# A change to a kernel

A Trainium2 kernel in raw Bass. Each change is traced through the code before it is run; then its result is given, and at the end why.

## The inputs

From the reference program:

~~~python
D_MODEL = 2048
BATCH = 1
SEQ = 256
DEPTH = 1
MIX_WIDTH = D_MODEL
ATTN_WIDTH = MIX_WIDTH // 2
SSM_WIDTH = MIX_WIDTH - ATTN_WIDTH
ATTN_HEAD_DIM = 128
ATTN_HEADS = ATTN_WIDTH // ATTN_HEAD_DIM
MOBA_BLOCK = 256
MOBA_TOPK = 3
Q_CHUNK = 32
SSM_HEAD_DIM = 64
SSM_HEADS = SSM_WIDTH // SSM_HEAD_DIM
SSM_GROUPS = 2
SSM_HEADS_PER_GROUP = SSM_HEADS // SSM_GROUPS
SSM_STATE = 128
SSM_CONV = 4
SSD_CHUNK = 128
XBC_WIDTH = SSM_WIDTH + 2 * SSM_GROUPS * SSM_STATE
IN_COLS = 3 * ATTN_WIDTH + SSM_WIDTH + XBC_WIDTH + SSM_HEADS
SPLIT_POINTS = (ATTN_WIDTH, 2 * ATTN_WIDTH, 3 * ATTN_WIDTH,
                3 * ATTN_WIDTH + SSM_WIDTH, 3 * ATTN_WIDTH + SSM_WIDTH + XBC_WIDTH)
D_FF = 5632
FFN_CONV = 3
EPS = 1e-6
ATTN_WIDTH_2 = D_MODEL // 2
HEAD_DIM_ATTN = 128
N_HEADS_ATTN = ATTN_WIDTH_2 // HEAD_DIM_ATTN
DILATION_PATTERNS = ((128, 1), (512, 4), (2048, 16))
RET_WIDTH = D_MODEL // 2
N_HEADS_RET = 4
RET_V_DIM = RET_WIDTH // N_HEADS_RET
RET_CHUNK = 128
def setup_inputs(seed=0):
    out = dict(first_inputs(seed))
    for name, value in second_inputs(seed + 1).items():
        if name != "x":
            out[name + "_2"] = value
    return out
def setup_inputs(seed=0):
    import zlib
    import numpy as np
    out = dict(_drawn_inputs(seed))
    spreads = {}
    factors = {'norm1_w': 2.876,
     'q_norm_w': 8.0,
     'k_norm_w': 8.0,
     'ssm_conv_b': 3.1,
     'ssm_norm_w': 4.646,
     'norm2_w': 4.511,
     'ffn_conv_b': 4.483,
     'norm_gain_2': 8.0,
     'b_ada_2': 4.977,
     'ret_decay_logit_f_2': 21.984,
     'final_gain_2': 23.03,
     'ret_decay_logit_b_2': 26.032}
    for name, (base, spread) in spreads.items():
        noise = np.random.default_rng([zlib.crc32(name.encode()), seed]).standard_normal(out[name].shape)
        drawn = base * np.exp(spread * noise) if base else spread * noise
        out[name] = __import__('jax').numpy.asarray(drawn.astype(out[name].dtype))
    for name, factor in factors.items():
        out[name] = (out[name] * factor).astype(out[name].dtype)
    return out
~~~

## The kernel

This version passes the check below. Parts that the changes do not touch are left out, as marked.

~~~python
from contextlib import ExitStack
import concourse.bass as bass
from concourse import mybir
F32 = mybir.dt.float32
F32R = mybir.dt.float32r
ALU = mybir.AluOpType
ACT = mybir.ActivationFunctionType
AX_X = mybir.AxisListType.X
P = 128
S = 256
D = 2048
DT = D // P
EPS = 1e-6
# ... lines 14 to 17 left out
FF_GROUPS = FF_TILES // 4
RET_HEADS = 4
RAW = 8
SPLIT = 4
LEAD = 4
B_IN, B_OUT, B_FF = 0, 11, 15
B_IN2 = B_FF + 3 * FF_GROUPS
B_OUT2 = B_IN2 + 14
BLOCKS = B_OUT2 + 4
G_IN, G_OUT, G_FF = 0, 11, 15
G_IN2 = G_FF + 6 * FF_GROUPS
G_OUT2 = G_IN2 + 14
IN_SLOTS, IN2_SLOTS = 8 * 11, 8 * 14
# ... lines 31 to 35 left out
NAT_SHIFT = 48
# ... lines 37 to 39 left out
             + [(2, k) for k in range(8)] + [(3, k) for k in range(8)])
def shifted(blk):
    if not isinstance(blk, int):
        return 0
    return NAT_SHIFT if blk - B_IN in NAT or blk - B_IN2 in NAT2 else 0
def head_tile(low, high, h):
# ... lines 46 to 52 stand in the diff
AT, _n = {}, 0
for _k, _w in COLS.items():
    AT[_k] = _n
    _n += _w
N_PARAMS = _n
ADA_TILES = 3 * D // P
ADA_STEP = 4
ADA_FIRST = ADA_TILES - ADA_STEP * (FF_GROUPS - 1)
def build(nc, xT, weights, w_dt, w_ada, c_rows, params, const1, const2, rows, outT):
    ctx = ExitStack()
    with ctx:
        at = [(nc.sbuf_base + 127) // 128 * 128]
        def place(name, shape, dtype=F32, offset=None):
# ... lines 66 to 68 left out
            if offset is None:
# ... lines 70 to 75 left out
        X, _ = place("X", [P, DT, S])
        raw, _ = place("raw", [P, RAW, 1024])
        whi, _ = place("whi", [P, SPLIT, 1024 + 64], F32R)
        wlo, _ = place("wlo", [P, SPLIT, 1024 + 64], F32R)
        at[0] += 192
        gh, _ = place("gh", [P, DT, S], F32R)
        at[0] += 0
        gl, _ = place("gl", [P, DT, S], F32R)
# ... lines 84 to 86 left out
        rb, _ = place("rb", [P, S])
        small, _ = place("small", [P, 512])
        modT, _ = place("modT", [P, 48])
        ones, ident, tri, ident32 = cst[:, 0:P], cst[:, P:2 * P], cst[:, 2 * P:3 * P], cst[:, 3 * P:]
# ... lines 91 to 104 left out
        HRT, _ = place("HRT", [P, 2, S], offset=o1)
        assert e <= area
        ACUM, _ = place("ACUM", [SSM_HEADS, 3, P], offset=area + 1024 * Q0)
# ... lines 108 to 126 left out
        TH, _ = place("TH", [P, 8, S], offset=area)
# ... lines 128 to 136 left out
        SQX4, _ = place("SQX4", [P, 2, 4, S], offset=ada_at)
        PS = ctx.enter_context(nc.psum_tensor("PS", [P, 8, 512], F32))
        def col(name, i=0, n=1):
            return prm[:, AT[name] + i:AT[name] + i + n]
        own = PS[:, 4:8, 0:S]
        rcol = small[:, 228:232].rearrange("p (k c) -> p k c", k=2)
        SQUARES, SUMS = (0, 4, 8, 15), (0, 3, 6, 7)
# ... lines 144 to 149 stand in the diff
        def seen(h, c):
            flat = SB1[:, h % 2, :, :].rearrange("p c d -> p (c d)")
            return flat[:, P:3 * P] if c else flat[:, 0:P]
        qk_norm = small[:, 272:273]
        def q_col(h, c):
            return small[:, 256 + 8 * (h // 4) + 4 * c + h % 4:257 + 8 * (h // 4) + 4 * c + h % 4]
# ... lines 156 to 164 left out
        s_lo = sem("s_lo")
        s_used = sem("s_used")
        s_warm = sem("s_warm")
        s_evac = sem("s_evac")
        s_gh, s_gl = sem("s_gh"), sem("s_gl")
        s_mask, s_wdt, s_c2, s_out = sem("s_mask"), sem("s_wdt"), sem("s_c2"), sem("s_out")
        s_ready = sem("s_ready")
        s_sq, s_sum, s_ss, s_root, s_rb = (sem("s_sq"), sem("s_sum"), sem("s_ss"), sem("s_root"), sem("s_rb"))
# ... lines 173 to 193 left out
        s_h, s_fin = sem("s_h"), sem("s_fin")
# ... lines 195 to 200 left out
        s_tile, s_part = sem("s_tile"), sem("s_part")
        s_fold, s_own, s_near, s_far = sem("s_fold"), sem("s_own"), sem("s_near"), sem("s_far")
        s_rcol, s_icol, s_spread, s_gain = sem("s_rcol"), sem("s_icol"), sem("s_spread"), sem("s_gain")
        s_copy, s_pool = sem("s_copy"), sem("s_pool")
        block = ctx.enter_context(nc.Block())
        @block.sync
        def _(sp):
            for j in range(RAW):
                if j < len(X_PARTS):
                    part = slice(*X_PARTS[j])
                    sp.dma_start(X[:, part, :], xT[:, part, :]).then_inc(s_x[j], 16)
                sp.dma_start(raw[:, j, :], weights[j, :, :]).then_inc(s_raw[j], 16)
            with sp.Fori(1, BLOCKS) as i:
                for j in range(RAW):
# ... lines 215 to 228 stand in the diff
            pool.dma_start(rows, ACUM[:, :, :].rearrange("p k l -> p (k l)")).then_inc(s_rows, 16)
            pool.wait_ge(s_rows, 16)
            pool.dma_start(EM[:, :, :, :].rearrange("p h k l -> p (h k l)"),
                           rows.rearrange("h l -> (h l)").unsqueeze(0).to_broadcast([P, SSM_HEADS * 3 * P])
                           ).then_inc(s_r, 16)
# ... lines 234 to 236 left out
            for b in range(2):
                pool.dma_start(ada_w[:, b, :], w_ada[b, :, :]).then_inc(s_adaw[b], 16)
            with pool.Fori(1, ADA_TILES // 2) as i:
                for b in range(2):
                    pool.wait_ge(s_ada, i * 2 + (b - 1))
# ... lines 242 to 250 stand in the diff
            def link(ins):
                links[0] += 1
                ins.then_inc(s_act, 1)
                act.wait_ge(s_act, links[0])
            def split(blk, j):
                blk, j = blk + j // RAW, j % RAW
                act.wait_ge(s_raw[j], blk * 16 + 16)
                act.wait_ge(s_used, blk * RAW + j + 1)
                first = shifted(blk)
                act.activation(whi[:, j % SPLIT, first:first + 1024], raw[:, j, :], ACT.Copy).then_inc(s_hi, 1)
# ... lines 261 to 263 left out
            def squares(k, c, buf):
                if k == 3 and c == 2:
                    act.activation(small[:, 241:242], col("eps"), ACT.Sqrt).then_inc(s_warm, 1)
                if k == 2 and c == 3:
                    act.wait_ge(s_al, FF_GROUPS)
                elif c >= 2 and k:
                    act.wait_ge(s_sum, SUMS[k] + c - 1)
                if c < 3 or k < 2:
# ... lines 272 to 284 stand in the diff
            def column_root(k):
                act.wait_ge(s_ss, k + 1)
                act.activation(rcol[:, k - 2, :], PS[:, 2 * late_par[k - 2], 0:2], ACT.Sqrt, bias=col("eps"),
                               scale=1.0 / D).then_inc(s_rcol, 1)
            def scaled_hi(name, first, end):
                for t in range(first, end):
                    act.activation(gh[:, t, :], X[:, t, :], ACT.Copy, scale=col(name, t)).then_inc(s_gh, 1)
            act.dma_start(prm[:, 0:DT], params[:, 0:DT]).then_inc(s_prm, 16)
            act.wait_ge(s_prm, 16)
            act.activation(small[:, 240:241], prm[:, 0:1], ACT.Copy).then_inc(s_warm, 1)
            for u in range(DT // 2):
# ... lines 296 to 298 left out
                for t in (2 * u, 2 * u + 1):
                    act.activation(gh[:, t, :], X[:, t, :], ACT.Copy, scale=col("norm1", t)).then_inc(s_gh, 1)
# ... lines 301 to 311 left out
            def ssm_base(g, t):
                act.wait_ge(s_evac, G_IN + g + 3)
# ... lines 314 to 316 left out
                act.activation(conv_acc[:, t, :], U[:, 4 * g + t, 3:3 + S], ACT.Identity,
                               bias=col("ssm_conv", w), scale=col("ssm_conv", w + 4)).then_inc(s_base, 1)
# ... lines 319 to 321 left out
            def gate_silu(buf, at, evac, signal):
                act.wait_ge(s_evac, evac)
                act.activation(buf[:, at:at + 4, :], buf[:, at:at + 4, :], ACT.Silu).then_inc(signal, 1)
            def head_squares(b, k):
# ... lines 326 to 329 left out
                act.wait_ge(s_evac, (G_IN + 9 if b else G_IN + 7) + 2)
                first = (Q1 if b else Q0) + 4 * k
                act.activation(HSQ[:, :, k, :], QKVZ[:, first:first + 4, :], ACT.Square).then_inc(s_nsq, 1)
            def head_root(b):
# ... lines 334 to 336 left out
                act.activation(HRT[:, :, :], PS[:, 7, :].rearrange("p (c d) -> p c d", c=2), ACT.Sqrt,
                               bias=col("eps"), scale=1.0 / P).then_inc(s_nrt, 1)
            def attention(step, h, layer):
                H = layer * HEADS + h
                SB, PTS = (SB2, PTS2) if layer else (SB1, PTS1)
# ... lines 342 to 492 left out
            first, last = 1, FF_GROUPS - 1
# ... lines 494 to 497 left out
            for d in range(4):
# ... lines 499 to 503 left out
                if d < 3:
                    act.wait_ge(s_evac, G_IN2 - 4 + d + 3)
                squares(2, d, SQX2)
                if d == 2:
                    act.activation(small[:, 241:242], col("eps"), ACT.Sqrt).then_inc(s_warm, 1)
            column_root(2)
            for t in range(DT):
                act.wait_ge(s_h, t + 1)
                act.activation(gh[:, t, :], TH[:, t % 8, :], ACT.Identity, bias=modT[:, t:t + 1]).then_inc(s_gh, 1)
# ... lines 513 to 515 left out
            def slot2(n):
                if n in (16, 17):
                    gate_silu(QB, ZA2 + 4 * (n - 16), G_IN2 + 2 + 2, s_zs)
                if n in (32, 33):
                    gate_silu(QB, ZR2 + 4 * (n - 32), G_IN2 + 4 + 2, s_zs)
                if n in (36, 38, 40, 42):
                    r = (n - 36) // 2
                    if r == 0:
                        act.wait_ge(s_c2, 16)
                    else:
                        act.wait_ge(s_dm, r)
                    for k in range(2):
                        act.activation(E12[:, k, :, :], c2[:, 2 + k, :, :], ACT.Exp,
                                       scale=small[:, 248 + 4 * k + r:249 + 4 * k + r]).then_inc(s_de, 1)
                for r in range(RET_HEADS):
                    step = n - (RET0 + 2 * r)
                    if step == 3:
                        act.wait_ge(s_or, r + 1)
                        if r >= 2:
                            act.wait_ge(s_rsum, r - 1)
                        act.activation(SQR[:, r % 2, :, :], PTS2[:, r % 2, :, :], ACT.Square
                                       ).then_inc(s_rsq, 1)
                    if step == 6:
                        act.wait_ge(s_rsum, r + 1)
                        act.activation(VS2[:, r % 2, :, :], PS[:, 7, 0:S].rearrange("p (c d) -> p c d", c=2), ACT.Sqrt,
                                       bias=col("eps"), scale=1.0 / S).then_inc(s_rrt, 1)
                if 0 <= n - (IN2_SLOTS - 8) < 6:
                    act.wait_ge(s_ry, 2 * RET_HEADS)
                    act.wait_ge(s_gated, 4)
                    converted(n - (IN2_SLOTS - 8), QB, ZR2, ZA2)
                attention_slot(n, ATT2, 0, 4, 1)
                attention_slot(n, ATT3, 4, 4, 1)
            for n in range(IN2_SLOTS):
                if n >= len(TURNS) - 2:
                    split(B_IN2, LEAD + n)
                if n % 8 == 7:
                    g = n // 8
                    act.wait_ge(s_used, 8 * B_IN2 + n + 1 + SPLIT)
                    act.activation(QB[:, 4 * g:4 * g + 4, :], acc_tiles((G_IN2 + g) % 2), ACT.Copy).then_inc(s_evac, 1)
                slot2(n)
            for s in range(32):
# ... lines 557 to 573 stand in the diff
            def link(ins):
                links[0] += 1
                ins.then_inc(s_dve, 1)
                dve.wait_ge(s_dve, links[0])
            def split(blk, j):
                blk, j = blk + j // RAW, j % RAW
                dve.wait_ge(s_hi, blk * RAW + j + 1)
                first = shifted(blk)
                dve.tensor_tensor(wlo[:, j % SPLIT, first:first + 1024], raw[:, j, :],
                                  whi[:, j % SPLIT, first:first + 1024].bitcast(F32), ALU.subtract).then_inc(s_lo, 1)
# ... lines 584 to 586 left out
            def finished(last, grp):
                dve.wait_ge(s_used, last + 1 + SPLIT)
                dve.wait_ge(s_evac, grp + 2)
            def add_to_x(last, grp, par, first):
                finished(last, grp)
                x = X[:, first:first + 4, :]
                dve.tensor_tensor(x, acc_tiles(par), x, ALU.add).then_inc(s_evac, 1)
            def scaled_lo(base, name, first, end):
                for t in range(first, end):
                    dve.wait_ge(s_gh, base + t + 1)
                    dve.scalar_tensor_tensor(gl[:, t, :], X[:, t, :], col(name, t), gh[:, t, :].bitcast(F32),
                                             ALU.mult, ALU.subtract).then_inc(s_gl, 1)
            def sum_chunk(k, c, buf):
                dve.wait_ge(s_sq, SQUARES[k] + c + 1)
                if c > 1:
                    dve.wait_ge(s_sum, SUMS[k] + c - 1)
                dve.tensor_tensor(buf[:, 0, :, :], buf[:, 0, :, :], buf[:, 1 if k else c, :, :], ALU.add).then_inc(s_sum, 1)
            def fold(k, c, buf):
                dve.wait_ge(s_sum, SUMS[k] + c)
                link(dve.tensor_tensor(buf[:, 0, 0:2, :], buf[:, 0, 0:2, :], buf[:, 0, 2:4, :], ALU.add))
                dve.tensor_tensor(buf[:, 0, 0, :], buf[:, 0, 0, :], buf[:, 0, 1, :], ALU.add).then_inc(s_fold, 1)
            def near(k, t, buf, count):
                dve.wait_ge(s_sq, SQUARES[k] + 4 + t)
# ... lines 610 to 619 stand in the diff
            dve.sem_inc(s_evac, 2)
            dve.memset(VS1[:, 0, :, :], 0.0).then_inc(s_zero, 1)
            dve.wait_ge(s_prm, 16)
            for u in range(DT // 2):
                for t in (2 * u, 2 * u + 1):
                    dve.wait_ge(s_gh, t + 1)
                    dve.scalar_tensor_tensor(gl[:, t, :], X[:, t, :], col("norm1", t), gh[:, t, :].bitcast(F32),
# ... lines 627 to 630 left out
            def ssm_evac(g):
                finished(8 * (B_IN + g) + 7, G_IN + g)
                dve.wait_ge(s_rb, 1)
                dve.tensor_tensor(U[:, 4 * g:4 * g + 4, 3:3 + S], acc_tiles((G_IN + g) % 2),
                                  rb[:, :].unsqueeze(1).to_broadcast([P, 4, S]), ALU.mult).then_inc(s_evac, 1)
            def ssm_taps(g, t):
                w = 5 * (4 * g + t)
                dve.wait_ge(s_base, 4 * g + t + 1)
                for k in range(3):
                    if k:
                        dve.wait_ge(s_tap, 12 * g + 3 * t + k)
                    dve.scalar_tensor_tensor(conv_acc[:, t, :], U[:, 4 * g + t, 2 - k:2 - k + S],
                                             col("ssm_conv", w + 3 - k), conv_acc[:, t, :], ALU.mult, ALU.add
                                             ).then_inc(s_tap, 1)
            def land(g):
                finished(8 * (B_IN + g) + 7, G_IN + g)
                if g in NAT:
# ... lines 648 to 652 left out
                    ins.then_inc(s_evac, 1)
                    return
                dve.tensor_tensor(QKVZ[:, 4 * (g - 3):4 * (g - 3) + 4, :], acc_tiles((G_IN + g) % 2),
                                  rb[:, :].unsqueeze(1).to_broadcast([P, 4, S]), ALU.mult).then_inc(s_evac, 1)
            W = [DTW[:, k, :] for k in range(6)]
            def dt_steps(n):
                if n == 6:
                    dve.memset(W[0][:, :], 0.0).then_inc(s_ready, 1)
                if n == 10:
                    dve.wait_ge(s_dtp, 1)
                    dve.tensor_tensor(DTG[:, :], PS[:, 5, 0:S], rb[:, :], ALU.mult).then_inc(s_dtg, 1)
# ... lines 664 to 670 left out
                if n == 14:
                    dve.wait_ge(s_spe, 1)
                    dve.tensor_scalar(W[3], W[2], 1.0, None, ALU.add).then_inc(s_sp, 1)
# ... lines 674 to 762 left out
            def attention(step, h, layer):
                H = layer * HEADS + h
                SB = SB2 if layer else SB1
# ... lines 766 to 1024 left out
            for t in range(DT + 1):
# ... lines 1026 to 1030 left out
                if t:
                    k = t - 1
                    dve.wait_ge(s_gh, 2 * DT + 6 + k + 1)
                    dve.scalar_tensor_tensor(gl[:, k, :], TH[:, k % 8, :], modT[:, k:k + 1], gh[:, k, :].bitcast(F32),
                                             ALU.add, ALU.subtract).then_inc(s_gl, 1)
                    if k in TURNS:
                        split(B_IN2 - 1, LEAD + 6 + TURNS.index(k))
            def decays(r):
# ... lines 1039 to 1045 left out
                dve.tensor_tensor(DM[:, r, :, :], E12[:, 0, :, :], E12[:, 1, :, :], ALU.add).then_inc(s_dm, 1)
# ... lines 1047 to 1067 left out
            def slot2(n):
                if n in (36, 38, 40, 42):
                    decays((n - 36) // 2)
                for r in range(RET_HEADS):
                    step = n - (RET0 + 2 * r)
                    if step == 0:
                        decayed(r)
                    if step == 2:
                        retained(r)
                    if step == 3:
                        dve.wait_ge(s_rsq, r + 1)
                        both = SQR[:, r % 2, :, :]
                        dve.tensor_tensor(both[:, 0, :], both[:, 0, :], both[:, 1, :], ALU.add).then_inc(s_rf, 1)
                    if step == 6:
                        gated(r)
                if 0 <= n - (IN2_SLOTS - 8) < 6:
                    converted(n - (IN2_SLOTS - 8), 3 * DT + 6, QB, ZR2, ZA2)
                attention_slot(n, ATT2, 0, 4, 1)
                attention_slot(n, ATT3, 4, 4, 1)
            for n in range(IN2_SLOTS):
                if n >= len(TURNS) - 2:
                    split(B_IN2, LEAD + n)
                slot2(n)
            for s in range(32):
# ... lines 1092 to 1128 stand in the diff
                for half in range(2):
                    kt = tiles[half]
                    if ready is not None:
                        pe.wait_ge(s_gl, ready(kt))
                    for t in range(4):
                        w = slice(512 * half + P * t, 512 * half + P * t + P)
                        pe.matmul(out[:, t, :], whi[:, b, w], hi[:, kt, :], start=first and half == 0 and (apart or t % 2 == 0),
                                  stop=False, skip_group_check=True)
                        pe.matmul(out[:, t, :], whi[:, b, w], lo[:, kt, :], start=False, stop=False,
                                  skip_group_check=True)
                        mm = pe.matmul(out[:, t, :], wlo[:, b, w], hi[:, kt, :], start=False, stop=last and half == 1,
                                       skip_group_check=True)
                mm.then_inc(s_used, 1)
            def product_first(n, out):
                pe.wait_ge(s_hi, n + 1)
                for kt in (2 * n, 2 * n + 1):
                    for x, signal in ((gh, s_gh), (gl, s_gl)):
                        pe.wait_ge(signal, kt + 1)
                        for t in range(4):
                            at = 512 * (kt % 2) + P * t
                            pe.matmul(out[:, t, :], whi[:, n, at:at + P], x[:, kt, :],
                                      start=kt == 0 and x is gh and t % 2 == 0, stop=False, skip_group_check=True)
                pe.wait_ge(s_lo, n + 1)
                for kt in (2 * n, 2 * n + 1):
                    for t in range(4):
                        at = 512 * (kt % 2) + P * t
                        mm = pe.matmul(out[:, t, :], wlo[:, n, at:at + P], gh[:, kt, :], start=False, stop=False,
                                       skip_group_check=True)
                mm.then_inc(s_used, 1)
            def product_high_first(out, need):
                for kt in range(2):
                    pe.wait_ge(s_gh, 2 * DT + 6 + kt + 1)
                    for w, x in ((whi, gh), (wlo, gh), (whi, gl)):
                        if x is gl:
                            pe.wait_ge(s_gl, need(kt))
                        for t in range(4):
                            at = 512 * kt + P * t
                            mm = pe.matmul(out[:, t, :], w[:, 0, at:at + P], x[:, kt, :],
                                           start=kt == 0 and w is whi and x is gh and t % 2 == 0, stop=False,
                                           skip_group_check=True)
                mm.then_inc(s_used, 1)
            def product_nat(b, par, tiles, first, last):
                for half in range(2):
                    kt, w = tiles[half], slice(NAT_SHIFT + 512 * half, NAT_SHIFT + 512 * half + 512)
                    for c in range(2):
                        out, m = PS[:, 2 * par + c, :], slice(P * c, P * c + P)
                        pe.matmul(out, gh[:, kt, m], whi[:, b, w], start=first and half == 0, stop=False,
                                  skip_group_check=True)
                        pe.matmul(out, gl[:, kt, m], whi[:, b, w], start=False, stop=False, skip_group_check=True)
                        mm = pe.matmul(out, gh[:, kt, m], wlo[:, b, w], start=False, stop=last and half == 1,
                                       skip_group_check=True)
                mm.then_inc(s_used, 1)
            def group(unit, j0, units, grp, par, hi, lo, need):
                pe.wait_ge(s_evac, grp + 1)
                for u in range(units):
                    pe.wait_ge(s_lo, unit + (u + 1))
                    if need is not None:
                        pe.wait_ge(s_gl, need(2 * u + 1))
                    product((j0 + u) % SPLIT, acc_tiles(par), (2 * u, 2 * u + 1), u == 0, u == units - 1, hi, lo)
            def last_pair(b, kts, first, unit, hi, lo):
                for t in range(4):
                    for u in range(2):
                        if t == 0:
                            pe.wait_ge(s_lo, unit + u + 1)
                        for half in range(2):
                            kt = kts[2 * u + half]
                            w = slice(512 * half + P * t, 512 * half + P * t + P)
                            pe.matmul(own[:, t, :], whi[:, b + u, w], hi[:, kt, :], start=first and u == 0 and half == 0,
                                      stop=False, skip_group_check=True)
                            pe.matmul(own[:, t, :], whi[:, b + u, w], lo[:, kt, :], start=False, stop=False,
                                      skip_group_check=True)
                            mm = pe.matmul(own[:, t, :], wlo[:, b + u, w], hi[:, kt, :], start=False,
                                           stop=(u == 1 and half == 1), skip_group_check=True)
                        if t == 3:
# ... lines 1203 to 1211 stand in the diff
                        pe.wait_ge(s_near, 2 * (k - 1))
                    else:
                        src = near_tile(k, t)
                        pe.wait_ge(s_sq, SQUARES[k] + 4 + t)
                    for c in range(2):
                        mm = pe.matmul(at[:, c:c + 1], src[:, P * c:P * c + P], ones[:, 0:1], start=(n == 0 and c == 0),
# ... lines 1218 to 1230 stand in the diff
            def whole(blk, grp, par, need):
                group(blk * 8, 0, 8, grp, par, gh, gl, need)
            def stream_in(blk, grp, n, need):
                g, u = n // 8, n % 8
                if u == 0:
                    pe.wait_ge(s_evac, grp + g + 1)
# ... lines 1237 to 1239 left out
                pe.wait_ge(s_lo, 8 * blk + n + 1)
                if g in (NAT if blk == B_IN else NAT2):
                    product_nat(n % SPLIT, (grp + g) % 2, (2 * u, 2 * u + 1), u == 0, u == 7)
# ... lines 1243 to 1246 left out
                product(n % SPLIT, acc_tiles((grp + g) % 2), (2 * u, 2 * u + 1), u == 0, u == 7, gh, gl,
                        ready=need if g == 0 else None)
            def stream_out(blk, grp, s, base, last=False):
                g, u = OUT_UNITS[s]
                if u == 0:
                    pe.wait_ge(s_evac, grp + g + 1)
                pe.wait_ge(s_lo, 8 * blk + s + 1)
                pe.wait_ge(s_gl, base + (1 + u if u < 6 else 2 * u - 4))
                product(s % SPLIT, own if last else acc_tiles((grp + g) % 2), (2 * u, 2 * u + 1), u == 0,
                        u == 7 and not last, gh, gl, apart=last)
            def sum_squares(k, buf):
                pe.wait_ge(s_fold, k + 1)
                if k:
                    pe.wait_ge(s_root, k)
                pe.matmul(PS[:, 4, 0:S], ones, buf[:, 0, 0, :], start=True, stop=True).then_inc(s_ss, 1)
# ... lines 1262 to 1264 left out
            pe.sem_inc(s_used, SPLIT)
            def attention(step, h, layer):
                H = layer * HEADS + h
                SB, PTS = (SB2, PTS2) if layer else (SB1, PTS1)
# ... lines 1269 to 1276 left out
                if step == 4:
# ... lines 1278 to 1284 left out
                    for c in range(2):
                        for b in range(2 if layer else c + 1):
                            src = SB[:, h % 2, c, P * b:P * b + P] if layer else seen(h, c)[:, P * b:P * b + P]
# ... lines 1288 to 1343 left out
            def slot1(n):
# ... lines 1345 to 1409 left out
                for b in range(2):
                    if n == NORMS[b]:
# ... lines 1412 to 1416 left out
                        for h in range(4):
                            mm = pe.matmul(PS[32 * h:32 * h + 32, 7, :], ones[:, 0:32], HSQ[:, h, :, :], start=True, stop=True,
                                           skip_group_check=True)
                        mm.then_inc(s_nr, 1)
                    if n == SPREADS[b]:
# ... lines 1422 to 1427 left out
                        for h in range(4):
                            mm = pe.matmul(PS[:, 5 + h // 2, S * (h % 2):S * (h % 2) + S],
                                           ident[:, 32 * h:32 * h + 1].to_broadcast([P, P]), HRT[:, 1, :], start=True, stop=True,
                                           skip_group_check=True)
# ... lines 1432 to 1458 left out
            def slot2(n):
                if n == 6:
                    idle(2)
                for r in reversed(range(RET_HEADS)):
                    step = n - (RET0 + 2 * r)
                    if step == 0:
                        pe.wait_ge(s_evac, G_IN2 + 8 + 2)
                        if r:
                            pe.wait_ge(s_rm, r)
                        for c in range(2):
                            mm = pe.matmul(PS[:, 5, S * c:S * c + S], QB[:, KR2 + r, P * c:P * c + P], QB[:, QR2 + r, :],
                                           start=True, stop=True)
                        mm.then_inc(s_rsc, 1)
                    if step == 2:
                        pe.wait_ge(s_rm, r + 1)
                        if r:
                            pe.wait_ge(s_or, r)
                        for e in range(2):
                            for c in range(2):
                                v = values(QB, VR2 + 4 * (r // 2), P)(c, S * (r % 2) + P * e)
                                mm = pe.matmul(PS[:, 6, S * e:S * e + S], v,
                                               SB2[:, r % 2, c, :], start=(c == 0), stop=(c == 1))
                        mm.then_inc(s_ro, 1)
                    if step == 6:
                        pe.wait_ge(s_rf, r + 1)
                        if r:
                            pe.wait_ge(s_rrt, r)
                        pe.matmul(PS[:, 7, 0:S], ones, SQR[:, r % 2, 0, :], start=True, stop=True).then_inc(s_rsum, 1)
                attention_slot(n, ATT2, 0, 4, 1)
                attention_slot(n, ATT3, 4, 4, 1)
            before = 2 * DT + 10
# ... lines 1490 to 1500 stand in the diff
def _out_units(w):
    u = _units(w)
    return [u[g, OUT_TILES[2 * k] // 2][None] for g, k in OUT_UNITS]
def _cols(v):
    return v.reshape(-1, P).T
def kernel(**inputs):
# ... lines 1507 to 1532 left out
    table = dict(norm1=_cols(a["norm1_w"][0]), norm2=_cols(a["norm2_w"][0]), ssm_norm=_cols(a["ssm_norm_w"][0]),
                 q_norm=_cols(a["q_norm_w"][0]), k_norm=_cols(a["k_norm_w"][0]), gain2=_cols(a["norm_gain_2"][0]),
                 final=_cols(a["final_gain_2"]), b_ada=_cols(a["b_ada_2"][0]),
# ... lines 1536 to 1538 left out
                 eps=np.full((P, 1), EPS, f))
# ... lines 1540 to 1558 left out
    outT = nc.dram_tensor("outT", (P, DT, S), F32, kind="ExternalOutput").ap()
# ... lines 1560 to 1564 left out
~~~

## The check

Each version is built for the chip and then run in the instruction-level simulator with its race detector on. The run must end, and the outputs must be finite and agree with the reference within bounds. A version can fail by a data race, a semaphore race, a deadlock, NaN or inf, wrong values, a read of memory that it has not written, or a refusal by the build. The simulator fills memory that was never written with NaN and refuses most reads of bytes that still belong to an earlier tile. The race detector takes semaphore waits and drains, with what follows from them, as order. Queue order serves between TensorE's matmuls and transposes, except in the row-tile case below; on another engine it does not order a compute instruction's write after an earlier compute instruction's read, whatever the distance. It also counts as data races, when nothing orders them, two engines on one PSUM bank and 32-partition quadrant, reads included; two matmuls from different row tiles of one tiling mode into one bank and quadrant; and two Pool instructions in which different Q7 cores both read or both write the same 16 partitions, the cores being counted from each operand's start partition. A wait on an engine's compute instruction covers its earlier compute instructions. Most reads of SBUF or PSUM bytes last written under another tensor's name are refused, padding included.

## Change 1, to the kernel above

~~~diff
--- before.py
+++ after.py
@@ -46,7 +46,7 @@
     return low + h if h < 4 else high + h - 4
 FIRST = 2
 GAINS = (15, 17, 18, 19, 20, 21, 22, 23, 25, 26, 27, 28)
-FINAL = ((4, 1), (5, 1), (6, 2), (8, 2), (10, 2))
+FINAL = (((4, 4), (8, 4), (12, 3)), ((4, 2), (6, 3), (9, 3), (12, 3)))
 X_PARTS = ((0, 2), (2, 4), (4, 8), (8, 12), (12, 16))
 COLS = dict(norm1=16, norm2=16, ssm_norm=8, q_norm=1, k_norm=1, gain2=16, final=16, b_ada=48,
             d_skip=8, ssm_conv=12 * 5, ffn_conv=88 * 4, dt_bias=1, a_log=1, decay=8, eps=1)
@@ -144,6 +144,8 @@
         late_par = ((G_IN2 - 1) % 2, (G_OUT2 + 3) % 2)
         def near_tile(k, t):
             return CG[:, t, :] if k == 2 else SQX4[:, 1, t, :]
+        def half_spread(c):
+            return PS[:, 2 * (late_par[1] if c else 1 - late_par[1]) + 1, 0:P]
         TURNS = (3, 5, 7, 9, 11, 13, 15)
         def spread(k):
             return PS[:, 2 * late_par[k - 2] + 1, 0:S]
@@ -215,14 +217,17 @@
                     sp.wait_ge(s_lo, i * RAW + (j + 1 - RAW))
                     sp.dma_start(raw[:, j, :], weights[bass.ds(i * RAW + j, 1), :, :].rearrange("a p n -> (a p) n")
                                  ).then_inc(s_raw[j], 16)
-            for n, (first, tiles) in enumerate(FINAL):
-                sp.wait_ge(s_fin, n + 1)
-                sp.dma_start(outT[:, first:first + tiles, :], X[:, first:first + tiles, :]).then_inc(s_out, 16)
-            sp.wait_ge(s_pool, 1)
-            sp.dma_start(outT[:, 0:4, :], X[:, 0:4, :]).then_inc(s_out, 16)
-            sp.wait_ge(s_fin, len(FINAL) + 2)
-            sp.dma_start(outT[:, 12:16, :], X[:, 12:16, :]).then_inc(s_out, 16)
-            sp.wait_ge(s_out, 16 * (len(FINAL) + 2))
+            for c in range(2):
+                m, done = slice(P * c, P * c + P), c * (len(FINAL[0]) + 1)
+                for n, (first, tiles) in enumerate(FINAL[c][:-1]):
+                    sp.wait_ge(s_fin, done + n + 1)
+                    sp.dma_start(outT[:, first:first + tiles, m], X[:, first:first + tiles, m]).then_inc(s_out, 16)
+                    if n == len(FINAL[c]) - 2:
+                        sp.wait_ge(s_pool, c + 1)
+                        sp.dma_start(outT[:, 0:4, m], X[:, 0:4, m]).then_inc(s_out, 16)
+                sp.wait_ge(s_fin, done + len(FINAL[c]) + 1)
+                sp.dma_start(outT[:, 12:16, m], X[:, 12:16, m]).then_inc(s_out, 16)
+            sp.wait_ge(s_out, 16 * (len(FINAL[0]) + len(FINAL[1]) + 2))
         @block.gpsimd
         def _(pool):
             pool.wait_ge(s_at, 2)
@@ -242,9 +247,11 @@
                     pool.dma_start(ada_w[:, b, :], w_ada[bass.ds(i * 2 + b, 1), :, :].rearrange("a p n -> (a p) n")
                                    ).then_inc(s_adaw[b], 16)
             pool.wait_ge(s_gain, 4)
-            pool.wait_ge(s_copy, 1)
-            x = X[:, 0:4, :]
-            pool.tensor_tensor(x, x, rb[:, :].unsqueeze(1).to_broadcast([P, 4, S]), ALU.mult).then_inc(s_pool, 1)
+            for c in range(2):
+                pool.wait_ge(s_copy, c + 1)
+                x = X[:, 0:4, P * c:P * c + P]
+                pool.tensor_tensor(x, x, rb[:, P * c:P * c + P].unsqueeze(1).to_broadcast([P, 4, P]), ALU.mult
+                                   ).then_inc(s_pool, 1)
         @block.scalar
         def _(act):
             links = [0]
@@ -272,13 +279,24 @@
                     act.activation(buf[:, (c > 0) * 1 if k else c, :, :], X[:, 4 * c:4 * c + 4, :], ACT.Square).then_inc(s_sq, 1)
                     return
                 for t in range(4):
-                    act.wait_ge(s_tile, 4 * (k - 2) + t + 1)
+                    act.wait_ge(s_tile, t + 1)
                     act.activation(near_tile(k, t), X[:, 12 + t, :], ACT.Square).then_inc(s_sq, 1)
-                    if k == 3 and t < 3:
-                        gained(12 + t, SQUARES[k] + 4 + t)
-            def gained(t, squared):
+            def gained(t, squared, m=slice(0, S)):
                 act.wait_ge(s_sq, squared)
-                act.activation(X[:, t, :], X[:, t, :], ACT.Copy, scale=col("final", t)).then_inc(s_gain, 1)
+                act.activation(X[:, t, m], X[:, t, m], ACT.Copy, scale=col("final", t)).then_inc(s_gain, 1)
+            def half_square(c, t):
+                m = slice(P * c, P * c + P)
+                act.wait_ge(s_tile, 4 + 4 * c + t + 1)
+                act.activation(near_tile(3, t)[:, m], X[:, 12 + t, m], ACT.Square).then_inc(s_sq, 1)
+                if t < 3:
+                    gained(12 + t, SQUARES[3] + 3 + 4 * c + t + 1, m)
+            def half_root(c):
+                act.wait_ge(s_ss, 4 + c)
+                act.activation(rcol[:, 1, c:c + 1], PS[:, 2 * late_par[1], c:c + 1], ACT.Sqrt, bias=col("eps"),
+                               scale=1.0 / D).then_inc(s_rcol, 1)
+            def half_copy(c):
+                act.wait_ge(s_spread, 2 + c)
+                act.activation(rb[:, P * c:P * c + P], half_spread(c), ACT.Copy).then_inc(s_copy, 1)
             def root(k, n):
                 act.wait_ge(s_ss, k + 1)
                 act.activation(rb[:, :], PS[:, 4, 0:S], ACT.Sqrt, bias=col("eps"), scale=1.0 / n).then_inc(s_root, 1)
@@ -557,17 +575,23 @@
                 if s < 28:
                     split(B_OUT2, LEAD + s)
                 slot2(IN2_SLOTS + s)
-                if s in (14, 16, 24, 31):
-                    c = (14, 16, 24, 31).index(s)
-                    if c < 3:
-                        act.wait_ge(s_evac, G_OUT2 + c + 3)
+                if s in (14, 16, 24):
+                    c = (14, 16, 24).index(s)
+                    act.wait_ge(s_evac, G_OUT2 + c + 3)
                     squares(3, c, SQX4)
                 if s in GAINS:
                     t = GAINS.index(s)
                     gained(t, SQUARES[3] + t // 4 + 1)
-            column_root(3)
-            act.wait_ge(s_spread, 3)
-            act.activation(rb[:, :], own[:, 0, :], ACT.Copy).then_inc(s_copy, 1)
+            for t in range(4):
+                half_square(0, t)
+            half_square(1, 0)
+            half_root(0)
+            half_square(1, 1)
+            half_copy(0)
+            half_square(1, 2)
+            half_square(1, 3)
+            half_root(1)
+            half_copy(1)
         @block.vector
         def _(dve):
             links = [0]
@@ -610,10 +634,6 @@
                 dve.wait_ge(s_near, count)
                 dve.wait_ge(s_fold, k + 1)
                 dve.tensor_tensor(buf[:, 0, 0, :], buf[:, 0, 0, :], near_tile(k, t), ALU.add).then_inc(s_near, 1)
-            def column_inverse(k):
-                dve.wait_ge(s_rcol, k - 1)
-                dve.reciprocal(rcol[:, k - 2, :], rcol[:, k - 2, :]).then_inc(s_icol, 1)
-                dve.wait_ge(s_spread, k - 1)
             def inverse_root(k):
                 dve.wait_ge(s_root, k + 1)
                 dve.reciprocal(rb[:, :], rb[:, :]).then_inc(s_rb, 1)
@@ -1092,37 +1112,65 @@
                 if s < 28:
                     split(B_OUT2, LEAD + s)
                 slot2(IN2_SLOTS + s)
-                if s in (13, 15, 23, 31):
-                    c = (13, 15, 23, 31).index(s)
-                    if c == 3:
-                        fold(3, 2, SQX4)
-                    else:
-                        finished(8 * B_OUT2 + s, G_OUT2 + c)
+                if s in (13, 15, 23):
+                    c = (13, 15, 23).index(s)
+                    finished(8 * B_OUT2 + s, G_OUT2 + c)
                     for t in range(4):
                         k = 4 * c + t
                         acc = acc_tiles((G_OUT2 + c) % 2)
-                        if c == 3:
-                            acc = own
-                            if t < 3:
-                                dve.wait_ge(s_own, 3 + t + 1)
-                            else:
-                                finished(8 * B_OUT2 + s, G_OUT2 + c)
                         dve.scalar_tensor_tensor(X[:, k, :], acc[:, t, :], modT[:, 32 + k:33 + k], X[:, k, :], ALU.mult,
-                                                 ALU.add).then_inc(s_tile if c == 3 else s_part, 1)
-                        if c == 3 and t in (1, 2):
-                            near(3, t - 1, SQX4, 1 + t)
-                    if c < 3:
-                        dve.wait_ge(s_part, 4 * c + 4)
-                        dve.sem_inc(s_evac, 1)
+                                                 ALU.add).then_inc(s_part, 1)
+                    dve.wait_ge(s_part, 4 * c + 4)
+                    dve.sem_inc(s_evac, 1)
                 if s in (16, 24):
                     sum_chunk(3, (16, 24).index(s) + 1, SQX4)
-            column_inverse(3)
-            dve.wait_ge(s_gain, 15)
-            for first, tiles in FINAL + ((12, 3),):
-                x = X[:, first:first + tiles, :]
-                dve.tensor_tensor(x, x, spread(3).unsqueeze(1).to_broadcast([P, tiles, S]), ALU.mult).then_inc(s_fin, 1)
-            dve.scalar_tensor_tensor(X[:, 15, :], X[:, 15, :], col("final", 15), spread(3), ALU.mult, ALU.mult
-                                     ).then_inc(s_fin, 1)
+            def half_tile(c, t):
+                m, k = slice(P * c, P * c + P), 12 + t
+                dve.wait_ge(s_own, 3 + 4 * c + t + 1)
+                dve.scalar_tensor_tensor(X[:, k, m], own[:, t, m], modT[:, 32 + k:33 + k], X[:, k, m], ALU.mult, ALU.add
+                                         ).then_inc(s_tile, 1)
+            def half_near(c, t):
+                m = slice(P * c, P * c + P)
+                dve.wait_ge(s_sq, SQUARES[3] + 3 + 4 * c + t + 1)
+                dve.wait_ge(s_near, 2 + 4 * c + t)
+                dve.tensor_tensor(SQX4[:, 0, 0, m], SQX4[:, 0, 0, m], near_tile(3, t)[:, m], ALU.add).then_inc(s_near, 1)
+            def half_inverse(c):
+                dve.wait_ge(s_rcol, 2 + c)
+                dve.reciprocal(rcol[:, 1, c:c + 1], rcol[:, 1, c:c + 1]).then_inc(s_icol, 1)
+            def half_scaled(c, n):
+                m = slice(P * c, P * c + P)
+                if n < len(FINAL[c]):
+                    first, tiles = FINAL[c][n]
+                    dve.wait_ge(s_gain, 12 if first < 12 else 15 + 3 * c)
+                    x = X[:, first:first + tiles, m]
+                    dve.tensor_tensor(x, x, half_spread(c).unsqueeze(1).to_broadcast([P, tiles, P]), ALU.mult
+                                      ).then_inc(s_fin, 1)
+                    return
+                dve.wait_ge(s_sq, SQUARES[3] + 3 + 4 * c + 4)
+                dve.scalar_tensor_tensor(X[:, 15, m], X[:, 15, m], col("final", 15), half_spread(c), ALU.mult, ALU.mult
+                                         ).then_inc(s_fin, 1)
+            fold(3, 2, SQX4)
+            dve.wait_ge(s_fold, 4)
+            for t in range(4):
+                half_tile(0, t)
+                if t:
+                    half_near(0, t - 1)
+            half_near(0, 3)
+            half_tile(1, 0)
+            half_inverse(0)
+            half_tile(1, 1)
+            half_near(1, 0)
+            half_tile(1, 2)
+            dve.wait_ge(s_spread, 2)
+            half_scaled(0, 0)
+            half_near(1, 1)
+            half_tile(1, 3)
+            for n in range(1, len(FINAL[0]) + 1):
+                half_scaled(0, n)
+            half_inverse(1)
+            dve.wait_ge(s_spread, 3)
+            for n in range(len(FINAL[1]) + 1):
+                half_scaled(1, n)
         @block.tensor
         def _(pe):
             def product(b, out, tiles, first, last, hi, lo, apart=False, ready=None):
@@ -1203,9 +1251,60 @@
                             mm.then_inc(s_used, 1)
                     if t < 3:
                         mm.then_inc(s_own, 1)
+            def last_half(c):
+                m = slice(P * c, P * c + P)
+                unit = 8 * B_OUT2 + 28
+                if c == 0:
+                    for u in range(4):
+                        pe.wait_ge(s_lo, unit + u + 1)
+                        if u < 3:
+                            for half in range(2):
+                                for t in range(4):
+                                    half_product(c, t, u, half)
+                            continue
+                        for t in range(4):
+                            for half in range(2):
+                                mm = half_product(c, t, u, half)
+                            mm.then_inc(s_own, 1)
+                    return
+                for t in range(4):
+                    for u in range(4):
+                        for half in range(2):
+                            mm = half_product(c, t, u, half)
+                        if (t, u) == (1, 1):
+                            half_sum(0)
+                        if (t, u) == (2, 1):
+                            half_turn(0)
+                    mm.then_inc(s_own, 1)
+                half_sum(1)
+                half_turn(1)
+            def half_product(c, t, u, half):
+                m, kt = slice(P * c, P * c + P), 8 + 2 * u + half
+                w = slice(512 * half + P * t, 512 * half + P * t + P)
+                pe.matmul(own[:, t, m], whi[:, u, w], gh[:, kt, m], start=False, stop=False, skip_group_check=True)
+                pe.matmul(own[:, t, m], whi[:, u, w], gl[:, kt, m], start=False, stop=False, skip_group_check=True)
+                return pe.matmul(own[:, t, m], wlo[:, u, w], gh[:, kt, m], start=False, stop=(u == 3 and half == 1),
+                                 skip_group_check=True)
+            def half_sum(c):
+                m = slice(P * c, P * c + P)
+                pe.wait_ge(s_near, 8 if c else 6)
+                if c:
+                    pe.wait_ge(s_rcol, 2)
+                order = (None, 2, 3) if c else (None,)
+                for n, t in enumerate(order):
+                    if t is not None:
+                        pe.wait_ge(s_sq, SQUARES[3] + 3 + 4 * c + t + 1)
+                    src = SQX4[:, 0, 0, m] if t is None else near_tile(3, t)[:, m]
+                    mm = pe.matmul(PS[:, 2 * late_par[1], c:c + 1], src, ones[:, 0:1], start=(n == 0),
+                                   stop=(n == len(order) - 1), skip_group_check=True)
+                mm.then_inc(s_ss, 1)
+            def half_turn(c):
+                pe.wait_ge(s_icol, 2 + c)
+                pe.matmul(half_spread(c), rcol[:, 1, c:c + 1].to_broadcast([P, P]), ident, start=True, stop=True
+                          ).then_inc(s_spread, 1)
             def column_squares(k, buf):
                 at = PS[:, 2 * late_par[k - 2], 0:2]
-                order = (1, 2, None, 3) if k == 2 else (None, 2, 3)
+                order = (1, 2, None, 3)
                 for n, t in enumerate(order):
                     if t is None:
                         src = buf[:, 0, 0, :]
@@ -1218,13 +1317,11 @@
                                        stop=(n == len(order) - 1), skip_group_check=True)
                 mm.then_inc(s_ss, 1)
                 pe.wait_ge(s_icol, k - 1)
-                for out in (spread(k), own[:, 0, :])[0:k - 1]:
-                    for c in range(2):
-                        mm = pe.matmul(out[:, P * c:P * c + P], rcol[:, k - 2, c:c + 1].to_broadcast([P, P]), ident,
-                                       start=(c == 0), stop=(c == 1), skip_group_check=True)
-                    mm.then_inc(s_spread, 1)
-                if k == 2:
-                    idle(2)
+                for c in range(2):
+                    mm = pe.matmul(spread(k)[:, P * c:P * c + P], rcol[:, k - 2, c:c + 1].to_broadcast([P, P]), ident,
+                                   start=(c == 0), stop=(c == 1), skip_group_check=True)
+                mm.then_inc(s_spread, 1)
+                idle(2)
             def idle(n):
                 for _ in range(n):
                     pe.matmul(PS[:, 4, 0:S], ident, cst[:, 16:16 + S], start=True, stop=True)
@@ -1490,11 +1587,13 @@
             for n in range(IN2_SLOTS):
                 stream_in(B_IN2, G_IN2, n, lambda kt: before + kt + 1)
                 slot2(n)
-            for s in range(30):
+            for s in range(28):
                 stream_out(B_OUT2, G_OUT2, s, before + DT, last=OUT_UNITS[s][0] == 3)
                 slot2(IN2_SLOTS + s)
-            last_pair(2, range(12, 16), False, 8 * B_OUT2 + 30, gh, gl)
-            column_squares(3, SQX4)
+            for s in range(28, 32):
+                slot2(IN2_SLOTS + s)
+            for c in range(2):
+                last_half(c)
 def _units(w):
     k, n = w.shape
     return w.reshape(k // 256, 2, P, n // 512, 512).transpose(3, 0, 2, 1, 4).reshape(n // 512, k // 256, P, 1024)
~~~

### Trace

1. Hunks in order.
- `FINAL` becomes one list per column half, of lengths 3 and 4.
- `half_spread(c)` is 128 columns of an odd PSUM bank.
- SP stores per half on `s_fin`, `s_pool`, `s_out`.
- Pool scales `X[:, 0:4]` per half on `s_copy`.
- ScalarE gains `half_square`, `half_root`, `half_copy`; `squares(3, 3)` and `column_root(3)` go.
- VectorE loses `column_inverse` and gains `half_tile`, `half_near`, `half_inverse`, `half_scaled`.
- TensorE gains `last_half`, `half_product`, `half_sum`, `half_turn`; `stream_out` stops at s = 27; `column_squares` serves k = 2 only.

2. Removed name. The old call `column_inverse(3)` goes with the definition. The k = 2 inverse lies in lines left out. The new waits `s_icol >= 2 + c` and `s_rcol >= 2 + c` assume one earlier increment each, from k = 2.

3. Banks. D_FF 5632 gives 44 tiles and `FF_GROUPS` 11 (`FF_TILES` is left out; `ADA_FIRST` = 48 − 40 = 8 fits). `G_IN2` = 81, `G_OUT2` = 95, `late_par` = (0, 0). The column sums go to bank 0, `half_spread(1)` is bank 1, `half_spread(0)` is bank 3. `own` is `PS[:, 4:8, 0:S]`, so `own[:, t, :]` is bank 4 + t, and both halves m = 0:128 and m = 128:256 lie in that one bank on all 128 partitions.

4. `s_own` counts. The base is 3 (the old wait was `3 + t + 1`). `last_half(0)` raises it to 4, 5, 6, 7 after the u = 3 products of t = 0..3. `last_half(1)` raises it to 8..11. `half_tile(c, t)` waits `3 + 4 * c + t + 1`, which gives 4..7 and 8..11. The counts match, and the data that each read needs is complete.

5. Is a bank of `own` read by VectorE while TensorE writes its other half? `half_tile(0, 0)` waits `s_own >= 4` and reads `own[:, 0, 0:128]` in bank 4. TensorE finishes t = 1, 2, 3 of `last_half(0)` and enters `last_half(1)`. Its loop starts `for t in range(4): for u in range(4): for half in range(2): mm = half_product(c, t, u, half)`. The first matmul is `pe.matmul(own[:, 0, 128:256], whi[:, 0, w], gh[:, 8, m], ...)`, again bank 4.
- The last TensorE wait before it is `pe.wait_ge(s_lo, unit + u + 1)` at u = 3, value `8 * B_OUT2 + 32`.
- That increment comes from `split(B_OUT2, LEAD + 27)` on VectorE at s = 27, which is issued before `fold(3, 2, SQX4)` and before every `half_tile`. It covers no `half_tile`.
- `half_product` contains no wait. No `pe.wait_ge(s_tile, ...)` appears in `last_half`.
- In the other direction `half_tile(0, 0)` waits only for `s_own` 4, not 8, so the read is not ordered after the write either.
The Trainium skill, "PSUM — Partial Sum Buffer", states that two engines on one bank and quadrant collide even when they touch disjoint columns, and that PSUM must be guarded by bank and quadrant rather than by address. The 24 matmuls of t = 0 and the VectorE read of bank 4 are unordered: a PSUM bank conflict.

6. The other banks of `own`. For t = 1, the matmuls at u = 0 and u = 1 write bank 5 before `half_sum(0)` is issued at `(t, u) == (1, 1)`, with no wait since step 5. `half_tile(0, 1)` reads bank 5 after `s_own` 5, so that pair is unordered too. `half_sum(0)` waits `s_near >= 6`, raised by `half_near(0, 3)`, which VectorE issues after `half_tile(0, 3)`. A wait on an engine's compute instruction covers its earlier compute instructions, so banks 6 and 7 are closed.

7. Accumulation. `stream_out` with `apart=last` starts each bank at u = 0 over all 256 columns. With four units left, s = 28..31 sit in slots `s % SPLIT` = 0..3 and use kt = 8..15, which matches `whi[:, u, w]` and `8 + 2 * u + half`. `OUT_UNITS` is partly left out. `start=False` adds onto set bits in both halves. The four `s_used` increments of units 28..31 are gone; the old waiter `finished(...)` at s = 31 is removed, and the splits up to `LEAD + 27` need `s_used` up to `8 * B_OUT2 + 32`, which is `SPLIT` plus 28 units. `s_gl` for kt up to 15 is covered through the `s_lo` wait only if the conversions precede split 27 on VectorE; `converted`, which covers kt up to 11, runs at n − 104 < 6, before that loop.

8. `s_sq`, `s_tile`, `s_gain`. `SQUARES[3]` = 15, three chunks give 18. `half_square` gives 19..26, and `half_near(c, t)` waits 19 + 4c + t. `s_tile` is 4 after k = 2; `half_tile` gives 5..12 and `half_square` waits 5 + 4c + t. `s_gain` is 12 after `GAINS`, 15 after half 0, 18 after `half_square(1, 2)`, matching `15 + 3 * c`. Each has a single incrementing engine in this stretch.

9. `s_near`, `s_ss`, `s_spread`. `s_near` is 2 at entry; half 0 gives 3..6. `half_near(1, 0)` waits 6 and gives 7, `half_near(1, 1)` waits 7 and gives 8, the value `half_sum(1)` waits for; tiles 2 and 3 of half 1 are added on TensorE after `s_sq` 25 and 26. `s_ss` goes 3 to 4 to 5, matching `4 + c`. `half_sum(1)` waits `s_rcol >= 2`, so `half_root(0)` has left bank 0. `s_spread` goes 1 to 2 to 3.

10. Is there a cycle? VectorE `half_inverse(0)` needs `half_root(0)`, behind `half_square(1, 0)`, which needs `half_tile(1, 0)` and `s_own` 8; TensorE gives 8 before `half_sum(0)`. `half_turn(0)` at (2, 1) needs `s_icol` 2, issued before `half_tile(1, 1)`. `half_near(1, 1)` needs `s_sq` 24, issued before `half_copy(0)`. `half_scaled(0, 2)` needs gain 15, already given. The chain resolves with no deadlock.

11. The spread banks. ScalarE `half_copy(0)` waits `s_spread >= 2` and reads `half_spread(0)`, bank 3. VectorE waits `s_spread >= 2` and `half_scaled(0, 0)` reads the same bank 3. The old code wrote two copies, `spread(3)` for VectorE and `own[:, 0, :]` for ScalarE; the new code writes one. `half_scaled(0, 0)` waits `s_gain >= 12`, long met, and nothing on `s_copy`. The last `s_sq` wait on VectorE is 23, earlier than the copy. Two engines read one bank unordered, which the check counts. The same holds for bank 1 with `half_copy(1)` and `half_scaled(1, 0)`.

12. Stores. `s_fin` gives 4 for half 0 and 5 for half 1; `done` = 4 for c = 1. Half 0 stores tiles 4..7, 8..11, 0..3, then 12..15 at `s_fin` 4. Half 1 stores 4..5, 6..8, 9..11, 0..3, then 12..15 at 9. That is 4 + 5 = 9 DMAs, equal to 3 + 4 + 2. All tiles and columns are covered.

13. Weighing. Operands and shapes are legal and no space is added, so the build should accept the kernel. Counts agree and no deadlock forms. First comes the unordered TensorE write and VectorE read of bank 4, then bank 5, then the double reads of banks 3 and 1. All lack a semaphore on every schedule, so the forecast is a data race on PSUM.

Verdict before the run: it fails with a data race (chance of passing: 3 in 100).

### Result

The version failed with a data race.

~~~text
PsumBankConflict: PSUM bank conflict (core 0): DVE READ(PS) and the earlier PE WRITE(PS) both use PSUM bank 4, partitions 0-31, and nothing orders them: the earlier instruction is PE instruction #12372 and engine DVE is only synchronized with PE instructions through #12353.
Prior Instruction I-12351 :  PE Matmult out=[dt.float32@PS_set+2176:[[4096, 128], [1, 128]]] in=[dt.float32r@gh_53_set+2176:[[4096, 128], [1, 128]], dt.float32r@whi_51_set:[[4352, 128], [1, 128]]] start_tensor_calc=False stop_tensor_calc=False tile_size=(128, 128) tile_position=(0, 0) 
Current Instruction I-4333 : DVE TensorScalarPtr wait:S[s_own]>=4 out=[dt.float32@X_49_set+3072:[[4096, 128], [1, 128]]] in=[dt.float32@PS_set+2048:[[4096, 128], [1, 128]], dt.float32@modT_59_set+44:[[48, 128], [1, 1]], dt.float32@X_49_set+3072:[[4096, 128], [1, 128]]] op0=AluOpType.mult reverse0=False op1=AluOpType.add reverse1=False apply_transpose=False is_tensor_scalar_addr=False is_scalar_tensor_tensor=True is_tensor_tensor_scan=False negate_second_output=False  update:S[s_tile]++1
~~~

## Trying a fix

Step 5 found it: PS+2048 is `own[:, 0, 0:128]` and PS+2176 its other half in bank 4. `last_half(1)` must wait on `s_tile` per t, which also closes step 6. Step 11's double reads of banks 3 and 1 need a second copy for ScalarE.

~~~diff
--- before.py
+++ after.py
@@ -297,5 +297,5 @@
             def half_copy(c):
                 act.wait_ge(s_spread, 2 + c)
-                act.activation(rb[:, P * c:P * c + P], half_spread(c), ACT.Copy).then_inc(s_copy, 1)
+                act.activation(rb[:, P * c:P * c + P], own[:, c, 0:P], ACT.Copy).then_inc(s_copy, 1)
             def root(k, n):
                 act.wait_ge(s_ss, k + 1)
@@ -1269,4 +1269,5 @@
                     return
                 for t in range(4):
+                    pe.wait_ge(s_tile, 4 + t + 1)
                     for u in range(4):
                         for half in range(2):
@@ -1301,6 +1302,8 @@
             def half_turn(c):
                 pe.wait_ge(s_icol, 2 + c)
-                pe.matmul(half_spread(c), rcol[:, 1, c:c + 1].to_broadcast([P, P]), ident, start=True, stop=True
-                          ).then_inc(s_spread, 1)
+                for out in (half_spread(c), own[:, c, 0:P]):
+                    mm = pe.matmul(out, rcol[:, 1, c:c + 1].to_broadcast([P, P]), ident, start=True, stop=True,
+                                   skip_group_check=True)
+                mm.then_inc(s_spread, 1)
             def column_squares(k, buf):
                 at = PS[:, 2 * late_par[k - 2], 0:2]
~~~

`s_tile` 5 to 8 comes from `half_tile(0, t)`, which needs only `s_own` 4 to 7, so no cycle forms. Banks 4 and 5 take ScalarE's copies after `s_icol` 2 and 3, behind `half_tile(1, 0)` and `half_tile(1, 1)`. `s_spread` still rises once per half, after both copies. The remaining risk is a second fault in the new tail, hidden so far or resting on left-out lines; a pass is likely. Chance of passing: 83 in 100.

The patched version passed the check.

The run confirms that the patched version passes in the simulator; it was not run on a chip. The patch cures the fault, at the cost of overlap: each bank's second-half products wait for VectorE's first-half read. The bank 3 and 1 edits were not tested alone. That step 11's reads "need a second copy" is too strong: a VectorE wait on `s_copy` at `c + 1` before `half_scaled(c, 0)` would order them too. "needs only `s_own` 4 to 7" is false: `half_near(0, 0)`, waiting on `s_sq` 19, precedes `half_tile(0, 2)`; still no cycle.

## Why change 1 failed

The check and the Trainium skill, "PSUM — Partial Sum Buffer", agree that order is owed per bank and quadrant, not per address. A chip would be harmed when the two accesses overlap in time (not run): `PSUM_COLLISION`, and the reader mostly gets wrong data. Before the change VectorE read `own[:, t, :]` after the last product into that bank, for t < 3 on `s_own`, for t = 3 on `finished`.

The trace in hindsight. Step 5 decided it, and its missing `s_tile` wait is what the patched version adds. Step 6's bank 5 pair went unreported; the same wait, taken once per t, orders it too. Step 11's double reads were never shown by a run; in the patched version VectorE keeps `half_spread(c)` and ScalarE reads `own[:, c, 0:P]`. Step 7's "only if" is false: `stream_out` for u = 7 of groups 0 to 2 waits on TensorE itself for `s_gl` at `base + 10`, before `last_half`. Steps 2, 3, 4, 7, 8 and 9 rested partly on left-out lines (`FF_TILES`, `OUT_UNITS`, entry counts of semaphores). The first run confirms that the build accepted the kernel and that `s_own` 4 releases the read. The patched version keeps the `s_rcol` and `s_icol` waits of step 2, and its pass agrees with those counts and with step 10's finding of no deadlock.

To carry over. When an accumulation is split into column halves so that one half is evacuated while TensorE computes the other, map each half to its PSUM bank: if they share a bank and quadrant, move one half to another bank or make TensorE wait on the reader. Two engines that only read one bank and quadrant need order or separate banks as well.
